# A change to a kernel

A Trainium2 kernel in raw Bass. Each change is traced through the code before it is run; then its result is given, and at the end why.

## The inputs

From the reference program:

~~~python
D_MODEL = 1024
BATCH = 1
SEQ = 512
DEPTH = 2
GRID_W = 64
Q_BLOCK = 128
ROPE_THETA = 10000.0
EPS = 1e-6
N_HEADS_A = 8
N_KV_A = 2
GROUP_A = N_HEADS_A // N_KV_A
HEAD_DIM_A = 64
WIDTH_A = N_HEADS_A * HEAD_DIM_A
N_HEADS_B = 8
Q_LORA = 384
KV_LORA = 256
QK_NOPE = 64
QK_ROPE = 32
V_DIM_B = 64
WIDTH_B = N_HEADS_B * V_DIM_B
IN_SIZES = (WIDTH_A, N_KV_A * HEAD_DIM_A, N_KV_A * HEAD_DIM_A, Q_LORA, KV_LORA, QK_ROPE, D_MODEL, D_MODEL)
IN_COLS = sum(IN_SIZES)
N_MOD = 6
N_EXPERTS = 16
N_GROUPS = 4
EXPERTS_PER_GROUP = N_EXPERTS // N_GROUPS
TOP_K = 2
D_EXPERT = 512
MOE_BLOCK = 128
kernel_name = "hybrid_gqa_mla_grouped_moe_encoder"
_drawn_inputs = setup_inputs
def setup_inputs(seed: int = 0) -> dict:
    key = jax.random.key(seed)
    ks = jax.random.split(key, 22)
    f32 = jnp.float32
    nrm = lambda k, shape, s: jax.random.normal(k, shape, f32) * s
    gain = lambda k, shape: 1.0 + 0.01 * jax.random.normal(k, shape, f32)
    return {
        "x": nrm(ks[0], (BATCH, SEQ, D_MODEL), 1.0),
        "c": nrm(ks[1], (BATCH, D_MODEL), 1.0),
        "w_ada": nrm(ks[2], (DEPTH, D_MODEL, N_MOD * D_MODEL), 0.5 * D_MODEL ** -0.5),
        "b_ada": nrm(ks[3], (DEPTH, N_MOD * D_MODEL), 0.01),
        "norm1": gain(ks[4], (DEPTH, D_MODEL)),
        "w_in": nrm(ks[5], (DEPTH, D_MODEL, IN_COLS), D_MODEL ** -0.5),
        "q_norm_a": gain(ks[6], (DEPTH, HEAD_DIM_A)),
        "k_norm_a": gain(ks[7], (DEPTH, HEAD_DIM_A)),
        "q_a_norm": gain(ks[8], (DEPTH, Q_LORA)),
        "kv_norm": gain(ks[9], (DEPTH, KV_LORA)),
        "w_q_b": nrm(ks[10], (DEPTH, Q_LORA, N_HEADS_B * (QK_NOPE + QK_ROPE)), Q_LORA ** -0.5),
        "w_kv_b": nrm(ks[11], (DEPTH, KV_LORA, N_HEADS_B * (QK_NOPE + V_DIM_B)), KV_LORA ** -0.5),
        "w_proj_a": nrm(ks[12], (DEPTH, WIDTH_A, D_MODEL), WIDTH_A ** -0.5),
        "w_proj_b": nrm(ks[13], (DEPTH, WIDTH_B, D_MODEL), WIDTH_B ** -0.5),
        "w_o": nrm(ks[14], (DEPTH, D_MODEL, D_MODEL), D_MODEL ** -0.5),
        "norm2": gain(ks[15], (DEPTH, D_MODEL)),
        "w_router": nrm(ks[16], (D_MODEL, N_EXPERTS), D_MODEL ** -0.5),
        "router_bias": nrm(ks[17], (N_EXPERTS,), 0.01),
        "w1": nrm(ks[18], (DEPTH, N_EXPERTS, D_MODEL, D_EXPERT), D_MODEL ** -0.5),
        "w3": nrm(ks[19], (DEPTH, N_EXPERTS, D_MODEL, D_EXPERT), D_MODEL ** -0.5),
        "w2": nrm(ks[20], (DEPTH, N_EXPERTS, D_EXPERT, D_MODEL), D_EXPERT ** -0.5),
        "norm_f": gain(ks[21], (D_MODEL,)),
    }
def setup_inputs(seed=0):
    import zlib
    import numpy as np
    out = dict(_drawn_inputs(seed))
    spreads = {}
    factors = {'norm1': 5.885,
     'q_norm_a': 8.0,
     'k_norm_a': 8.0,
     'q_a_norm': 8.0,
     'kv_norm': 8.0,
     'norm_f': 5.486}
    for name, (base, spread) in spreads.items():
        noise = np.random.default_rng([zlib.crc32(name.encode()), seed]).standard_normal(out[name].shape)
        drawn = base * np.exp(spread * noise) if base else spread * noise
        out[name] = __import__('jax').numpy.asarray(drawn.astype(out[name].dtype))
    for name, factor in factors.items():
        out[name] = (out[name] * factor).astype(out[name].dtype)
    return out
~~~

## The kernel

This version passes the check below. Parts that the changes do not touch are left out, as marked.

~~~python
from contextlib import ExitStack
import numpy as np
import concourse.bass as bass
from concourse import mybir
P = 128
D = 1024
SEQ = 512
NT = SEQ // P
NC = D // P
DEPTH = 2
NMOD = 6
GRID_W = 64
THETA = 10000.0
EPS = 1e-6
HD = 64
# ... lines 16 to 20 left out
Z_ITEMS = ((0, 512), (512, 256), (768, 384), (1152, 288))
Z_V, Z_QL, Z_KVL, Z_KR = 640, 768, 1152, 1408
E = 16
EG = 4
F = 512
BIG = 3.0e38
R = 6
NONE = 2 * SEQ
# ... lines 29 to 37 left out
PASSES = 11
EXPERT_RANK = (None, 13, 5, 6, 7, 8, 9, 10, 0, 1, 11, 12, 2, 3, 4, 14)
# ... lines 40 to 50 left out
STATIC = 1
RANKED = E - STATIC
def rows_by_rank():
    first, rows = [None] * RANKED, [0] * RANKED
    for p, tiles in enumerate(TILES):
        for j, at, n in tiles:
            r = EXPERT_RANK[j]
            if r is not None:
                first[r] = p * P + at if first[r] is None else first[r]
# ... lines 60 to 67 left out
             (15, 0, 1), (14, 1, 2), (15, 1, 3), (13, 2, 4), (14, 2, 6), (15, 2, 0))
MOE_SLOT = {(j, m): s for j, m, s in MOE_LOADS}
# ... lines 70 to 78 stand in the diff
PRE = [1 if s < ADA_PRE else 0 for s in range(R)]
# ... lines 80 to 86 left out
    return n + (PRE[s] + sum(LOADS[s::R]) if s < R else 0)
# ... lines 88 to 94 stand in the diff
        n = width // 4
        inv = (np.float32(1.0) / np.power(np.float32(THETA), np.arange(n, dtype=np.float32) / np.float32(n))).astype(np.float32)
        ang = np.concatenate([row[:, None] * inv, col[:, None] * inv], axis=-1).astype(np.float32)
# ... lines 98 to 113 stand in the diff
    for p, tiles in enumerate(TILES):
        for j, at, n in tiles:
            if EXPERT_RANK[j] is None:
                c[:, C_ST + STATIC + j] += n
                c[:, C_ST + j] = P * p + min(a for i, a, _ in tiles if i == j)
    c[:, C_BC:C_BC + RANKED] = first
    c[:, C_BC + RANKED:C_BC + 2 * RANKED] = rows
# ... lines 121 to 127 stand in the diff
    b_ada_v = b_ada.rearrange("l (g q n) -> l g q n", q=4, n=512)
    mod_d = nc.dram_tensor("mod_d", [DEPTH, NMOD * D], f32, kind="Internal").ap()
    xn_d = nc.dram_tensor("xn_d", [SEQ, D], f32, kind="Internal").ap()
    ys_d = nc.dram_tensor("ys_d", [SEQ * 2, D], f32, kind="Internal").ap()
# ... lines 132 to 143 left out
    with ExitStack() as ctx:
        def sb(name, shape, dt=f32):
            return ctx.enter_context(nc.sbuf_tensor(name, shape, dt))
# ... lines 147 to 150 left out
        hT = sb("hT", [P, NC, SEQ])
# ... lines 152 to 156 left out
        reg_f = sb("reg_f", [P, 2048])
        cst = sb("cst", [P, C_N])
        ones = sb("ones", [P, P])
# ... lines 160 to 176 left out
        flag_i = sb("flag_i", [1, 1], i32)
        order_i = sb("order_i", [1, RANKED], i32)
        lim = sb("lim", [P, 2, E])
        cond = sb("cond", [P, 2, NC])
        gw = sb("gw", [P, 2, NT])
        table = sb("table", [P, 2 * E], i32)
        cnt_i = sb("cnt_i", [P, E], i32)
# ... lines 184 to 190 stand in the diff
        sin_b = cst[:, C_SB:C_SB + 64].rearrange("p (t n) -> p t n", t=NT)
# ... lines 192 to 213 left out
        prob = reg_f[:, 0:2048].rearrange("p (b s n) -> p b s n", b=2, s=2)
# ... lines 215 to 218 left out
        zsq = reg_f[:, 0:1280].rearrange("p (b n) -> p b n", b=2)
        rot = reg_f[:, 1280:1920].rearrange("p (b n) -> p b n", b=2)
        rot_b = reg_f[:, 0:512].rearrange("p (b n) -> p b n", b=2)
        sg_m = reg_f[:, :].rearrange("p (b g n) -> p b g n", b=2, g=2)
        nx_w = vb[:, :, :].rearrange("p t n -> p (t n)").rearrange("p (c n) -> p c n", c=NC)
        nx_acc = reg_d[:, 0:2048]
        wo_t = reg_f[:, 0:1024].rearrange("p (b n) -> p b n", b=2)
# ... lines 226 to 241 stand in the diff
        beyond = reg_f[:, 1024:1024 + 8 * (PASSES + 1)].rearrange("p (q n) -> p q n", n=PASSES + 1)
        in_pass = reg_f[:, 1152:1152 + 8 * PASSES].rearrange("p (q n) -> p q n", n=PASSES)
# ... lines 244 to 261 left out
        bank = [ctx.enter_context(nc.psum_tensor(f"bank{k}", [P, 512], f32)) for k in range(8)]
# ... lines 263 to 327 left out
        oh_s = sem("one_hots")
        rk_r = sem("ranks_ready")
        ds_s = sem("counts_and_slots")
        tp_r = sem("slot_table_psum_ready")
        tb_s = sem("slot_table_ready")
        ord_s = sem("expert_order_ready")
# ... lines 334 to 343 left out
        ov_sl = sem("extra_slots_of_tokens")
        ov_tp = sem("extra_table_psum_ready")
        ov_tb = sem("extra_table_ready")
# ... lines 347 to 361 left out
        def wait(eng, s, value):
            eng.wait_ge(s, value)
            eng.sem_inc(ticks, 1)
# ... lines 365 to 379 left out
        def _(sp):
# ... lines 381 to 392 left out
            def load_z(layer, i):
                at, n = Z_ITEMS[i]
# ... lines 395 to 399 left out
            with sp.Fori(0, DEPTH) as l:
# ... lines 401 to 403 left out
                def load_pa(k, at):
                    for s in range(2):
                        sp.dma_start(slot(k % R, 4, 512)[s * HD:(s + 1) * HD, :, :], pa_v[l, s][:, :, at:at + 512]).then_inc(w_rdy[k % R], 16)
# ... lines 407 to 459 left out
                load_w3(0, 0)
# ... lines 461 to 473 stand in the diff
                load_w3(2, rank[2])
                wait(sp, h1_r, l * PASSES + 1)
# ... lines 476 to 481 stand in the diff
                load_w3(4, rank[4])
                wait(sp, h1_r, l * PASSES + 2)
# ... lines 484 to 497 stand in the diff
                load_w3(6, rank[6])
                wait(sp, h1_r, l * PASSES + 4)
# ... lines 500 to 505 stand in the diff
                load_w3(8, rank[8])
                wait(sp, h1_r, l * PASSES + 5)
# ... lines 508 to 521 stand in the diff
                load_w3(10, rank[10])
                wait(sp, y_r, (l * PASSES + 5) * 2)
# ... lines 524 to 529 stand in the diff
                load_w3(12, rank[12])
                wait(sp, y_r, (l * PASSES + 6) * 2)
# ... lines 532 to 545 stand in the diff
                load_w3(14, rank[14])
# ... lines 547 to 578 left out
        def _(pool):
            pool.dma_start(cst[:, :], consts).then_inc(c_in_s, 16)
            pool.memset(ones[:, :], 1.0).then_inc(ones_s, 1)
# ... lines 582 to 590 left out
            with pool.Fori(0, DEPTH) as l:
# ... lines 592 to 614 left out
                def gather(p):
# ... lines 616 to 618 left out
                    pool.indirect_dma_start(xg[:, b, :], None, xn_d, bass.IndirectOffsetOnAxis(table[:, p:p + 1], 0),
                                            bounds_check=SEQ - 1, oob_is_err=False).then_inc(xg_s[b], 16)
                def scatter(p):
                    b = p % 2
# ... lines 623 to 632 stand in the diff
                    scatter(p)
                def body(e, n):
                    wait(pool, ov_free, n + 1)
                    pool.tensor_copy(idx[:, 0:1], table[:, bass.ds(e, 1)]).then_inc(ov_i, 1)
                    pool.tensor_copy(idy[:, 0:1], table[:, bass.ds(e + E, 1)]).then_inc(ov_i, 1)
                    wait(pool, ov_i, n * 2 + 2)
                    pool.indirect_dma_start(xg[:, 0, :], None, xn_d, bass.IndirectOffsetOnAxis(idx[:, 0:1], 0),
                                            bounds_check=SEQ - 1, oob_is_err=False).then_inc(ov_x, 16)
                    wait(pool, ov_ye, n * 2 + 2)
                    pool.indirect_dma_start(ys_d, bass.IndirectOffsetOnAxis(idy[:, 0:1], 0), ysb[:, 0, :], None,
                                            bounds_check=2 * SEQ - 1, oob_is_err=False).then_inc(ov_st, 16)
                    wait(pool, ov_st, n * 16 + 16)
                    pool.sem_inc(ov_free, 1)
                def new_table(n, m):
                    for b in range(2):
                        wait(pool, ys_st[b], (l + 1) * (16 * gathers(b)))
                    wait(pool, ov_tb, m + 1)
# ... lines 650 to 653 left out
        def _(act):
# ... lines 655 to 677 left out
            def evac(l, g, dst, **kw):
                act.wait_ge(tr_r, l * TR + (g + 1))
                A(dst, bank[g % 2][0:dst.shape[0], 0:SEQ], ACT.Identity, **kw).then_inc(tr_e, 1)
            def warm_root(n):
# ... lines 682 to 685 left out
                A(warm[:, :], ones[:, 0:1], ACT.Sqrt).then_inc(wm_s, 1)
            warm_root(0)
            with act.Fori(0, DEPTH) as l:
# ... lines 689 to 698 left out
                for i, (at, n) in enumerate(Z_ITEMS):
# ... lines 700 to 707 left out
                    for t in range(NT):
# ... lines 709 to 711 left out
                        if i == 1:
                            A(va[:, t, :], src[:, P:2 * P], ACT.Copy)
                            A(z[:, t, at:at + P], src[:, 0:P], ACT.Copy).then_inc(z_e, 1)
# ... lines 715 to 717 left out
                        else:
                            A(z[:, t, at:at + n], src[:, 0:n], ACT.Copy).then_inc(z_e, 1)
                        if i == 3:
# ... lines 721 to 726 left out
                            A(reg_f[:, QL:QL + KVL], z[:, t, Z_KVL:Z_KVL + KVL], ACT.Square, accum_out=stz[:, t, 11:12]).then_inc(zl_s, 1)
# ... lines 728 to 735 left out
                def attend(u0, n, probT):
                    for k in range(n + 1):
                        if k < n:
                            u = u0 + k
                            for h in range(2):
                                at = 2 * (u % 2) + h
# ... lines 742 to 744 left out
                                A(prob[:, u % 2, h, :], bank[4 + at][:, :], ACT.Exp, bias=nmax[:, at:at + 1],
                                  accum_out=lsum[:, at:at + 1]).then_inc(ex_s, 1)
# ... lines 747 to 754 left out
                for hf in range(2):
                    for g in range(2 * NT):
# ... lines 757 to 762 left out
                        if g < NT:
                            A(qn[:, t, :, :], src[:, 0:384], ACT.Copy, scale=float(KD) ** -0.5).then_inc(nat_e, 1)
# ... lines 765 to 793 left out
                A(reg_f[:, 0:64], bank[2][:, 0:64], ACT.Sigmoid).then_inc(sc_s, 1)
# ... lines 795 to 833 left out
        def _(v):
            TT, TS, STT = v.tensor_tensor, v.tensor_scalar, v.scalar_tensor_tensor
# ... lines 836 to 850 left out
            def mean_square(base, t):
                v.wait_ge(sq_s, base * NT + (t + 1))
                TS(ssq[:, t:t + 1], ssq[:, t:t + 1], 1.0 / D, EPS, ALU.mult, ALU.add).then_inc(ms_s, 1)
            def scaled(base, t):
# ... lines 855 to 857 left out
                return TS(xn[:, t, :], x[:, t, :], rstd[:, t:t + 1], None, ALU.mult).then_inc(xn_s, 1)
            def combine(layer, t):
# ... lines 860 to 862 left out
                STT(x[:, t, :], cy[t][:, 1, :], gw[:, 1, t:t + 1], x[:, t, :], ALU.mult, ALU.add).then_inc(x2, 1)
# ... lines 864 to 872 left out
            with v.Fori(0, DEPTH) as l:
                v.tensor_copy(gain2[:, :], gain_n[:, bass.ds(l + DEPTH, 1), :].rearrange("p o c -> p (o c)"))
                v.tensor_copy(gain1[:, :], gain_n[:, bass.ds(l, 1), :].rearrange("p o c -> p (o c)"))
                for t in range(NT):
# ... lines 877 to 880 left out
                    if t == 0:
# ... lines 882 to 887 left out
                        STT(cur[:, 1, :], cur[:, 1, :], 1.0, gain1[:, :], ALU.add, ALU.mult).then_inc(cur_s, 1)
                for t in range(NT):
                    v.wait_ge(zsq_s, l * NT + (t + 1))
                    v.tensor_reduce(stz[:, t, 0:10], zsq[:, t % 2, :].rearrange("p (h n) -> p h n", n=HD), X, ALU.add).then_inc(zst_s, 1)
                v.drain()
                TS(stz[:, :, 0:10], stz[:, :, 0:10], 1.0 / HD, EPS, ALU.mult, ALU.add).then_inc(zms_s, 1)
# ... lines 894 to 898 left out
                for t in range(NT):
# ... lines 900 to 906 left out
                    rotate(heads[:, :, 0:32], heads[:, :, 32:64],
                           cos_a[:, t:t + 1, :].broadcast_to([P, QK_HEADS, 32]),
                           sin_a[:, t:t + 1, :].broadcast_to([P, QK_HEADS, 32]), rr[0], rr[1]).then_inc(qk_s, 1)
                v.wait_ge(zl_s, l * NT + NT)
                TS(stz[:, :, 10:11], stz[:, :, 10:11], 1.0 / QL, EPS, ALU.mult, ALU.add)
                TS(stz[:, :, 11:12], stz[:, :, 11:12], 1.0 / KVL, EPS, ALU.mult, ALU.add).then_inc(zms_s, 1)
# ... lines 913 to 929 left out
                def attend(u0, n, pairs):
                    for k in range(n + 3):
                        if 1 <= k < n + 1:
                            u = u0 + k - 1
                            for h in range(2):
                                at = 2 * (u % 2) + h
# ... lines 936 to 938 left out
                                TS(prob[:, u % 2, h, :], prob[:, u % 2, h, :], linv[:, at:at + 1], None, ALU.mult).then_inc(pn_s, 1)
                        if k < n:
                            u = u0 + k
                            for h in range(2):
                                at = 2 * (u % 2) + h
                                v.wait_ge(s_r, (l * UNITS + u) * 2 + (h + 1))
                                v.tensor_reduce(nmax[:, at:at + 1], bank[4 + at][:, :], X, ALU.max, negate=True).then_inc(mx_s, 1)
# ... lines 946 to 953 left out
                for hf in range(2):
                    v.tensor_copy(kn[:, :, :, HD:KD], kr[:, :, :].unsqueeze(2).broadcast_to([P, NT, 4, RD]))
                    v.wait_ge(nat_e, l * 16 + (hf * 8 + 4))
                    r4 = [rot_b[:, k, :].rearrange("p (t h n) -> p t h n", t=NT, h=4) for k in range(2)]
                    cb = cos_b.unsqueeze(2).broadcast_to([P, NT, 4, 16])
                    sn = sin_b.unsqueeze(2).broadcast_to([P, NT, 4, 16])
# ... lines 960 to 962 left out
                STT(cur[:, 3, :], cur[:, 3, :], 1.0, gain2[:, :], ALU.add, ALU.mult).then_inc(cur2_s, 1)
                def next_sum(q):
                    with v.If(l < DEPTH - 1):
                        dst = nx_acc[:, q * P:(q + 1) * P]
                        v.wait_ge(nl_s, l * (16 * NX) + 16 * (q + 1))
                        TS(dst, nx_w[:, 0, :], cond[:, 0, 0:1], None, ALU.mult)
                        for c in range(1, NC):
                            v.drain()
                            ins = STT(dst, nx_w[:, c, :], cond[:, 0, c:c + 1], dst, ALU.mult, ALU.add)
# ... lines 972 to 983 left out
                for k in range(8):
# ... lines 985 to 989 left out
                    TT(xs, xs, wo_t[:, k % 2, :], ALU.add).then_inc(x1, 1)
# ... lines 991 to 1008 stand in the diff
                bg = biased.rearrange("p t (g e) -> p (t g) e", g=EG)
                ps = reg_f[:, 640:736].rearrange("p (g k) -> p g k", k=6)
# ... lines 1011 to 1044 stand in the diff
                v.drain()
                TT(r_b, oh2, score, ALU.mult)
                v.drain()
                v.tensor_reduce(gw[:, 1, :], r_b, X, ALU.add)
                v.drain()
                TT(r_s[:, 52:56], gw[:, 0, :], gw[:, 1, :], ALU.add)
                v.drain()
                v.reciprocal(r_s[:, 56:60], r_s[:, 52:56])
                v.drain()
                for k in range(2):
                    TT(gw[:, k, :], gw[:, k, :], r_s[:, 56:60], ALU.mult)
                with v.If(l < DEPTH - 1):
                    v.wait_ge(nb_s, l * 16 + 16)
# ... lines 1058 to 1128 stand in the diff
                    v.drain()
                    v.wait_ge(h3_r, at + 1)
# ... lines 1131 to 1152 left out
                        TT(ysb[:, 0, cols], bank[6 + h][:, :], g2_row[:, cols], ALU.mult).then_inc(ov_ye, 1)
# ... lines 1154 to 1167 stand in the diff
                extra_blocks(v, n_ov, n_tab, body, new_table)
            for t in range(NT + 1):
                if t < NT:
                    combine(DEPTH - 1, t)
                if t:
# ... lines 1173 to 1177 left out
                    STT(xn[:, u, :], x[:, u, :], rstd[:, u:u + 1], nf_row, ALU.mult, ALU.mult).then_inc(out_s, 1)
        @block.tensor
        def _(pe):
# ... lines 1181 to 1205 left out
            with pe.Fori(0, DEPTH) as l:
# ... lines 1207 to 1240 left out
                for c in range(5):
                    at = Z_QL + c * P
# ... lines 1243 to 1315 left out
                for hf in range(2):
# ... lines 1317 to 1332 left out
                    def mla_values(k, h, kc):
                        at = (2 * (k // NT) + h) * HD
                        return vb[:, kc, at:at + HD]
# ... lines 1336 to 1357 left out
                for k in range(8):
# ... lines 1359 to 1370 left out
                    if n == 1 and t >= 1:
# ... lines 1372 to 1377 stand in the diff
                    for m in range(2):
                        for c in range(NC):
# ... lines 1380 to 1396 stand in the diff
                        pe.wait_ge(tr_e, g + (k - 1))
# ... lines 1398 to 1400 left out
                def up(tokens, w1s, w3s, s1, s3):
                    for s, bk, done in ((w1s, 4, s1), (w3s, 5, s3)):
# ... lines 1403 to 1405 left out
                        ins.then_inc(done, 1)
                def down(s, done):
                    w = slot(s, 4, D)
                    for n in range(2):
# ... lines 1410 to 1412 left out
                        ins.then_inc(done, 1)
# ... lines 1414 to 1420 left out
                def places(p):
                    return sorted({j for j, at, n in TILES[p]})
                def up_tiles(p, m, bk, c):
                    for j, at, n in TILES[p]:
                        ins = pe.matmul(bank[bk][at:at + n, :], xsT[:, p % 2, c, at:at + n], slot(MOE_SLOT[j, m], NC, F)[:, c, :],
# ... lines 1426 to 1438 left out
                for p in range(PASSES):
                    g = l * TR + (TR_X0 + 2 + 3 * p)
                    pe.wait_ge(tr_e, g - 1)
                    for m, done in ((0, h1_r), (1, h3_r)):
# ... lines 1443 to 1448 left out
                        ins.then_inc(done, 1)
# ... lines 1450 to 1478 left out
                pe.wait_ge(y_e, (l * PASSES + PASSES) * 2)
# ... lines 1480 to 1486 stand in the diff
    from concourse.bass_utils import run_bass_kernel_spmd
# ... lines 1488 to 1491 left out
    arrays = {f"in_{n}": np.ascontiguousarray(inputs[n]) for n in names}
    arrays["in_constants"] = constants()
    args = [nc.dram_tensor(n, a.shape, mybir.dt.from_np(a.dtype), kind="ExternalInput").ap() for n, a in arrays.items()]
    out = nc.dram_tensor("out_0", (1, SEQ, D), mybir.dt.float32, kind="ExternalOutput").ap()
# ... lines 1496 to 1498 left out
~~~

## The check

Each version is built for the chip and then run in the instruction-level simulator with its race detector on. The run must end, and the outputs must be finite and agree with the reference within bounds. A version can fail by a data race, a semaphore race, a deadlock, NaN or inf, wrong values, a read of memory that it has not written, or a refusal by the build. The simulator fills memory that was never written with NaN and refuses most reads of bytes that still belong to an earlier tile.

## Change 1, to the kernel above

~~~diff
--- before.py
+++ after.py
@@ -70,9 +70,9 @@
 TR_N1, TR_QK, TR_LAT, TR_N2, TR_X0 = 0, 8, 13, 34, 42
 TR_MLA = (18, 26)
 AW = 2048
-C_ID, C_UT, C_CA, C_SA, C_CB, C_SB, C_GW, C_EW, C_TK, C_RW, C_IO = 0, 128, 256, 384, 512, 576, 640, 644, 660, 664, 672
-C_TR, C_KE, C_P0, C_BC, C_ST = 800, 816, 832, 844, 874
-C_N = 876
+C_ID, C_UT, C_CA, C_SA, C_CB, C_SB, C_IO = 0, 128, 256, 384, 512, 576, 640
+C_ON, C_IB, C_KE, C_P0, C_BC, C_ST, C_TR = 192, 656, 720, 736, 748, 778, 780
+C_N = 812
 GQA_PAIRS = [(j, t) for j in range(4) for t in range(NT)]
 def slot_loads(k):
     return sum(LOADS[j] for j in range(k % R, k + 1, R))
@@ -88,7 +88,11 @@
 def constants():
     c = np.zeros((P, C_N), np.float32)
     c[:, C_ID:C_ID + P] = np.eye(P, dtype=np.float32)
-    c[:, C_UT:C_UT + P] = np.triu(np.ones((P, P), np.float32), 1)
+    def halves(a):
+        return (np.ascontiguousarray(a, np.float32).view(np.uint32) >> 16).astype(np.uint16).view(np.float32)
+    c[:, C_UT:C_UT + P // 2] = halves(np.triu(np.ones((P, P)), 1))
+    c[:, C_ON:C_ON + P // 2] = halves(np.ones((P, P)))
+    c[:, C_IB:C_IB + P // 2] = halves(np.tile(np.arange(P), (P, 1)))
     pos = np.arange(SEQ)
     row, col = (pos // GRID_W).astype(np.float32), (pos % GRID_W).astype(np.float32)
     for width, cc, cs in ((HD, C_CA, C_SA), (RD, C_CB, C_SB)):
@@ -98,16 +102,14 @@
         for at, f in ((cc, np.cos), (cs, np.sin)):
             t = f(ang.astype(np.float64)).astype(np.float32).reshape(NT, P, width // 2)
             c[:, at:at + NT * width // 2] = t.transpose(1, 0, 2).reshape(P, -1)
-    c[:, C_GW:C_GW + EG] = EG - np.arange(EG)
-    c[:, C_EW:C_EW + E] = E - np.arange(E)
-    token = np.arange(NT)[None, :] * P + np.arange(P)[:, None]
-    c[:, C_TK:C_TK + NT] = token
+    c[:, C_IO:C_IO + E] = np.arange(E)
     for k in range(2):
-        c[:, C_RW + k * NT:C_RW + (k + 1) * NT] = 2 * token + k - NONE
-    c[:, C_IO:C_IO + P] = np.arange(P)
-    for k in range(2):
-        c[:, C_TR + k * 8:C_TR + (k + 1) * 8:2] = token
-        c[:, C_TR + k * 8 + 1:C_TR + (k + 1) * 8:2] = 2 * token + k - NONE
+        for t in range(NT):
+            at = C_TR + 4 * (k * NT + t)
+            c[:, at] = np.arange(P)
+            c[:, at + 1] = 2 * np.arange(P) + k
+            c[:, at + 2] = P * (t - NT)
+            c[:, at + 3] = 2 * P * (t - NT)
     c[:, C_KE:C_KE + E] = E - 1 - np.arange(E)
     c[:, C_P0:C_P0 + PASSES + 1] = P * np.arange(PASSES + 1)
     first, rows = rows_by_rank()
@@ -121,7 +123,7 @@
     return c
 def trunk(nc, x_in, c_in, w_ada, b_ada, norm1, w_in, q_norm_a, k_norm_a, q_a_norm, kv_norm, w_q_b,
           w_kv_b, w_proj_a, w_proj_b, w_o, norm2, w_router, router_bias, w1, w3, w2, norm_f, consts, out):
-    f32, i32 = mybir.dt.float32, mybir.dt.int32
+    f32, i32, b16 = mybir.dt.float32, mybir.dt.int32, mybir.dt.bfloat16
     ALU = mybir.AluOpType
     ACT = mybir.ActivationFunctionType
     X = mybir.AxisListType.X
@@ -184,7 +186,9 @@
         idx = sb("idx", [P, 1], i32)
         idy = sb("idy", [P, 1], i32)
         ident = cst[:, C_ID:C_ID + P]
-        utri = cst[:, C_UT:C_UT + P]
+        utri_b = cst[:, C_UT:C_UT + P // 2].bitcast(b16)
+        ones_b = cst[:, C_ON:C_ON + P // 2].bitcast(b16)
+        iota_b = cst[:, C_IB:C_IB + P // 2].bitcast(b16)
         cos_a = cst[:, C_CA:C_CA + 128].rearrange("p (t n) -> p t n", t=NT)
         sin_a = cst[:, C_SA:C_SA + 128].rearrange("p (t n) -> p t n", t=NT)
         cos_b = cst[:, C_CB:C_CB + 64].rearrange("p (t n) -> p t n", t=NT)
@@ -226,16 +230,20 @@
         sq_j = reg_f[:, 1024:2048]
         def rt(k):
             return reg_f[:, k * 64:(k + 1) * 64].rearrange("p (t e) -> p t e", t=NT)
-        score, biased, oh1, oh2, r_a, r_b = (rt(k) for k in range(6))
+        score, biased, oh1, oh2, r_b = (rt(k) for k in (0, 1, 2, 3, 5))
+        ra_b = reg_f[:, 256:288].bitcast(b16)
         r_s = reg_f[:, 448:640]
-        upto = r_s[:, 64:128].rearrange("p (t e) -> p t e", t=NT)
         oh12 = reg_f[:, 128:256].rearrange("p (k n) -> p k n", k=2)
-        oh_x = reg_f[:, 0:128].rearrange("p (k n) -> p k n", k=2)
+        oh_x = reg_f[:, 1536:1664].rearrange("p (k n) -> p k n", k=2)
         row_k = reg_f[:, 744:752]
         pass_k = reg_f[:, 752:760]
-        chosen = reg_f[:, 768:768 + 16 * PASSES].rearrange("p (q w n) -> p q w n", q=2 * NT, w=2)
-        chosen_x = reg_f[:, 768:1024].rearrange("p (k t n) -> p k t n", k=2, t=NT)
-        slot_of = reg_f[:, 1024:2048].rearrange("p (q n) -> p q n", n=P)
+        chosen = reg_f[:, 768:768 + 16 * PASSES].bitcast(b16).rearrange("p (q w n) -> p q w n", q=2 * NT, w=4)
+        chosen_x = reg_f[:, 768:1024].bitcast(b16).rearrange("p (q w n) -> p q w n", q=2 * NT, w=4)
+        slot_of = reg_f[:, 1024:1536].bitcast(b16).rearrange("p (q n) -> p q n", n=P)
+        beat, beat_g = (reg_f[:, at:at + 12 * n].rearrange("p (g e k) -> p g e k", e=EG, k=EG - 1) for at, n in ((1024, 4 * NT), (1216, NT)))
+        wins, wins_g, pair_g = reg_f[:, 1280:1344], reg_f[:, 1344:1360], reg_f[:, 1360:1376]
+        first_two = reg_f[:, 1408:1536].rearrange("p (k n) -> p k n", k=2)
+        either = reg_f[:, 1536:1600]
         more = order_p = reg_f[:, 1024:1024 + RANKED * RANKED].rearrange("p (e r) -> p e r", e=RANKED)
         rank_oh = reg_f[:, 1280:1280 + RANKED * RANKED].rearrange("p (e r) -> p e r", e=RANKED)
         lim_p = reg_f[:, 1536:1536 + 2 * RANKED * RANKED].rearrange("p (m e r) -> p m e r", m=2, e=RANKED)
@@ -461,13 +469,19 @@
                 wait(sp, ya_r, l * 8 + 8)
                 load_w2(0, 0)
                 wait(sp, ord_s, l + 1)
-                rank = [None if r is None else sp.value_load(order_i[0:1, r:r + 1], min_val=0, max_val=E - 1) for r in EXPERT_RANK]
+                def expert_at(j):
+                    r = EXPERT_RANK[j]
+                    return sp.value_load(order_i[0:1, r:r + 1], min_val=0, max_val=E - 1)
+                rank = [None] * E
+                rank[1] = expert_at(1)
                 wait(sp, yb_r, l * 8 + 8)
                 load_w1(1, rank[1])
                 wait(sp, xg_s[0], l * (16 * gathers(0)) + 16)
                 wait(sp, wo_r, l * 8 + 8)
                 load_w3(1, rank[1])
+                rank[2] = expert_at(2)
                 load_w1(2, rank[2])
+                rank[3] = expert_at(3)
                 wait(sp, lg_r, l + 1)
                 load_w1(3, rank[3])
                 wait(sp, xn_st, l * 64 + 64)
@@ -476,6 +490,7 @@
                 load_w3(3, rank[3])
                 wait(sp, h1_r, l * PASSES + 1)
                 load_w2(1, rank[1])
+                rank[4] = expert_at(4)
                 wait(sp, h3_r, l * PASSES + 1)
                 load_w1(4, rank[4])
                 wait(sp, h3_r, l * PASSES + 1)
@@ -484,14 +499,17 @@
                 load_w2(2, rank[2])
                 wait(sp, h3_r, l * PASSES + 2)
                 load_w2(3, rank[3])
+                rank[5] = expert_at(5)
                 wait(sp, y_r, (l * PASSES + 1) * 2)
                 load_w1(5, rank[5])
                 wait(sp, y_r, (l * PASSES + 1) * 2)
                 load_w3(5, rank[5])
                 wait(sp, h1_r, l * PASSES + 3)
                 load_w2(4, rank[4])
+                rank[6] = expert_at(6)
                 wait(sp, h3_r, l * PASSES + 3)
                 load_w1(6, rank[6])
+                rank[7] = expert_at(7)
                 wait(sp, y_r, (l * PASSES + 2) * 2)
                 load_w1(7, rank[7])
                 wait(sp, h1_r, l * PASSES + 4)
@@ -500,6 +518,7 @@
                 load_w3(7, rank[7])
                 wait(sp, h3_r, l * PASSES + 4)
                 load_w2(5, rank[5])
+                rank[8] = expert_at(8)
                 wait(sp, h3_r, l * PASSES + 4)
                 load_w1(8, rank[8])
                 wait(sp, y_r, (l * PASSES + 3) * 2)
@@ -508,14 +527,17 @@
                 load_w2(6, rank[6])
                 wait(sp, h1_r, l * PASSES + 5)
                 load_w2(7, rank[7])
+                rank[9] = expert_at(9)
                 wait(sp, h3_r, l * PASSES + 5)
                 load_w1(9, rank[9])
                 wait(sp, h3_r, l * PASSES + 5)
                 load_w3(9, rank[9])
                 wait(sp, y_r, (l * PASSES + 4) * 2)
                 load_w2(8, rank[8])
+                rank[10] = expert_at(10)
                 wait(sp, y_r, (l * PASSES + 4) * 2)
                 load_w1(10, rank[10])
+                rank[11] = expert_at(11)
                 wait(sp, h1_r, l * PASSES + 6)
                 load_w1(11, rank[11])
                 wait(sp, h3_r, l * PASSES + 6)
@@ -524,6 +546,7 @@
                 load_w3(11, rank[11])
                 wait(sp, y_r, (l * PASSES + 5) * 2)
                 load_w2(9, rank[9])
+                rank[12] = expert_at(12)
                 wait(sp, h1_r, l * PASSES + 7)
                 load_w1(12, rank[12])
                 wait(sp, h3_r, l * PASSES + 7)
@@ -532,14 +555,17 @@
                 load_w2(10, rank[10])
                 wait(sp, h1_r, l * PASSES + 8)
                 load_w2(11, rank[11])
+                rank[13] = expert_at(13)
                 wait(sp, h1_r, l * PASSES + 8)
                 load_w1(13, rank[13])
                 wait(sp, h3_r, l * PASSES + 8)
                 load_w3(13, rank[13])
                 wait(sp, h3_r, l * PASSES + 8)
                 load_w2(12, rank[12])
+                rank[14] = expert_at(14)
                 wait(sp, y_r, (l * PASSES + 7) * 2)
                 load_w1(14, rank[14])
+                rank[15] = expert_at(15)
                 wait(sp, h1_r, l * PASSES + 9)
                 load_w1(15, rank[15])
                 wait(sp, h3_r, l * PASSES + 9)
@@ -623,10 +649,11 @@
                     wait(pool, y_e, (l * PASSES + p) * 2 + 2)
                     pool.indirect_dma_start(ys_d, bass.IndirectOffsetOnAxis(table[:, PASSES + p:PASSES + p + 1], 0), ysb[:, b, :], None,
                                             bounds_check=2 * SEQ - 1, oob_is_err=False).then_inc(ys_st[b], 16)
-                wait(pool, tb_s, l + 1)
+                wait(pool, tb_s, l * 2 + 1)
                 wait(pool, x1, l * 8 + 8)
                 for p in range(3):
                     gather(p)
+                wait(pool, tb_s, l * 2 + 2)
                 for p in range(PASSES):
                     if p + 3 < PASSES:
                         gather(p + 3)
@@ -991,18 +1018,13 @@
                     if n == 1:
                         mean_square(l * 2 + 1, t)
                         scaled(l * 2 + 1, t)
-                def top1(vals, ramp, onehot, tmp, mx):
-                    n = vals.shape[2]
-                    v.tensor_reduce(mx, vals, X, ALU.max)
-                    v.drain()
-                    TT(tmp, vals, mx.unsqueeze(2).broadcast_to([P, NT, n]), ALU.is_equal)
-                    v.drain()
-                    TT(tmp, tmp, ramp.unsqueeze(1).broadcast_to([P, NT, n]), ALU.mult)
-                    v.drain()
-                    v.tensor_reduce(mx, tmp, X, ALU.max)
-                    v.drain()
-                    TT(onehot, tmp, mx.unsqueeze(2).broadcast_to([P, NT, n]), ALU.is_equal)
-                    v.drain()
+                def beats(dst, b):
+                    TT(dst[:, :, 0:3, 0], b[:, :, 0:3], b[:, :, 1:4], ALU.is_ge)
+                    TT(dst[:, :, 3:4, 0], b[:, :, 3:4], b[:, :, 0:1], ALU.is_gt)
+                    TT(dst[:, :, 0:2, 1], b[:, :, 0:2], b[:, :, 2:4], ALU.is_ge)
+                    TT(dst[:, :, 2:4, 1], b[:, :, 2:4], b[:, :, 0:2], ALU.is_gt)
+                    TT(dst[:, :, 0:1, 2], b[:, :, 0:1], b[:, :, 3:4], ALU.is_ge)
+                    TT(dst[:, :, 1:4, 2], b[:, :, 1:4], b[:, :, 0:3], ALU.is_gt)
                 v.wait_ge(sc_s, l + 1)
                 TT(biased, score, rbias[:, :].unsqueeze(1).broadcast_to([P, NT, E]), ALU.add)
                 v.drain()
@@ -1011,34 +1033,78 @@
                 TT(ps[:, :, 0:3], bg[:, :, 0:3], bg[:, :, 1:4], ALU.add)
                 TT(ps[:, :, 3:5], bg[:, :, 0:2], bg[:, :, 2:4], ALU.add)
                 TT(ps[:, :, 5:6], bg[:, :, 0:1], bg[:, :, 3:4], ALU.add)
-                v.drain()
-                gs = r_s[:, 0:16].rearrange("p (t g) -> p t g", t=NT)
-                gt = r_s[:, 16:32].rearrange("p (t g) -> p t g", t=NT)
-                gh = r_s[:, 32:48].rearrange("p (t g) -> p t g", t=NT)
-                mx = r_s[:, 48:52]
-                v.tensor_reduce(r_s[:, 0:16], ps, X, ALU.max)
-                v.drain()
-                top1(gs, cst[:, C_GW:C_GW + EG], gh, gt, mx)
-                sel = r_s[:, 32:48].unsqueeze(2).broadcast_to([P, NT * EG, EG])
-                ra_g = r_a.rearrange("p t (g e) -> p (t g) e", g=EG)
-                TT(ra_g, bg, sel, ALU.mult)
-                TS(r_s[:, 64:80], r_s[:, 32:48], 1.0, BIG, ALU.subtract, ALU.mult)
-                v.drain()
-                TT(ra_g, ra_g, r_s[:, 64:80].unsqueeze(2).broadcast_to([P, NT * EG, EG]), ALU.add)
-                v.drain()
-                ew = cst[:, C_EW:C_EW + E]
-                top1(r_a, ew, oh1, r_b, mx)
-                STT(r_a, oh1, -BIG, r_a, ALU.mult, ALU.add)
-                v.drain()
-                top1(r_a, ew, oh2, r_b, mx)
-                TT(r_a, oh1, oh2, ALU.add)
-                v.drain()
-                v.tensor_copy(upto[:, 0, :], r_a[:, 0, :])
-                TT(upto[:, 1, :], r_a[:, 0, :], r_a[:, 1, :], ALU.add)
-                TT(upto[:, 3, :], r_a[:, 2, :], r_a[:, 3, :], ALU.add)
-                v.drain()
-                TT(upto[:, 2, :], upto[:, 1, :], r_a[:, 2, :], ALU.add)
-                TT(upto[:, 3, :], upto[:, 1, :], upto[:, 3, :], ALU.add).then_inc(oh_s, 1)
+                beats(beat, bg)
+                v.tensor_reduce(pair_g, ps, X, ALU.max)
+                v.drain()
+                v.tensor_reduce(wins, beat.rearrange("p g e k -> p (g e) k"), X, ALU.add)
+                beats(beat_g, pair_g.rearrange("p (t g) -> p t g", t=NT))
+                v.drain()
+                for k in range(2):
+                    TS(first_two[:, k, :], wins, float(EG - 1 - k), None, ALU.is_equal)
+                TS(either, wins, float(EG - 2), None, ALU.is_ge)
+                v.tensor_reduce(wins_g, beat_g.rearrange("p t g k -> p (t g) k"), X, ALU.add)
+                v.drain()
+                won = wins_g.unsqueeze(2).broadcast_to([P, NT * EG, EG])
+                STT(ra_b.rearrange("p (g e) -> p g e", e=EG), won, float(EG - 1),
+                    either.rearrange("p (g e) -> p g e", e=EG), ALU.is_equal, ALU.mult).then_inc(oh_s, 1)
+                for k in range(2):
+                    STT(oh12[:, k, :].rearrange("p (g e) -> p g e", e=EG), won, float(EG - 1),
+                        first_two[:, k, :].rearrange("p (g e) -> p g e", e=EG), ALU.is_equal, ALU.mult)
+                v.wait_ge(rk_r, l + 1)
+                rank = bank[3][:, 0:NT * E].rearrange("p (t e) -> p t e", t=NT)
+                count = bank[3][:, NT * E:(NT + 1) * E]
+                key = r_s[:, 64:80]
+                STT(key, count, float(E), cst[:, C_KE:C_KE + E], ALU.mult, ALU.add)
+                v.drain()
+                TT(more, key[:, STATIC:E].unsqueeze(1).broadcast_to([P, RANKED, RANKED]),
+                   key[:, STATIC:E].unsqueeze(2).broadcast_to([P, RANKED, RANKED]), ALU.is_gt)
+                v.drain()
+                v.tensor_reduce(r_s[:, 80:80 + RANKED], more, X, ALU.add)
+                v.drain()
+                TT(rank_oh, r_s[:, 80:80 + RANKED].unsqueeze(2).broadcast_to([P, RANKED, RANKED]),
+                   cst[:, C_IO:C_IO + RANKED].unsqueeze(1).broadcast_to([P, RANKED, RANKED]), ALU.is_equal)
+                v.drain()
+                TT(order_p[0:1], rank_oh[0:1].rearrange("p e r -> p r e"),
+                   cst[0:1, C_IO + STATIC:C_IO + E].unsqueeze(1).broadcast_to([1, RANKED, RANKED]), ALU.mult)
+                for m in range(2):
+                    TT(lim_p[:, m], rank_oh,
+                       cst[:, C_BC + m * RANKED:C_BC + (m + 1) * RANKED].unsqueeze(1).broadcast_to([P, RANKED, RANKED]), ALU.mult)
+                v.drain()
+                v.tensor_reduce(r_s[0:1, 96:96 + RANKED], order_p[0:1], X, ALU.add)
+                v.tensor_reduce(lim[:, :, STATIC:E], lim_p, X, ALU.add)
+                v.drain()
+                v.tensor_copy(order_i[:, :], r_s[0:1, 96:96 + RANKED]).then_inc(ord_s, 1)
+                TT(r_b, rank, lim[:, 0:1, :].broadcast_to([P, NT, E]), ALU.add)
+                TT(biased, rank, lim[:, 1:2, :].broadcast_to([P, NT, E]), ALU.is_ge)
+                v.drain()
+                STT(r_b, biased, float(2 * P * PASSES), r_b, ALU.mult, ALU.add)
+                v.drain()
+                rb_k = reg_f[:, 320:384].unsqueeze(1).broadcast_to([P, 2, NT * E])
+                TT(oh_x, oh12, rb_k, ALU.mult)
+                v.drain()
+                v.tensor_reduce(row_k, oh_x.rearrange("p k (t e) -> p (k t) e", e=E), X, ALU.add)
+                v.drain()
+                TT(beyond, row_k.unsqueeze(2).broadcast_to([P, 2 * NT, PASSES + 1]),
+                   cst[:, C_P0:C_P0 + PASSES + 1].unsqueeze(1).broadcast_to([P, 2 * NT, PASSES + 1]), ALU.is_ge)
+                v.drain()
+                v.tensor_reduce(pass_k, beyond[:, :, 1:PASSES + 1], X, ALU.add)
+                TT(in_pass, beyond[:, :, 0:PASSES], beyond[:, :, 1:PASSES + 1], ALU.subtract)
+                v.drain()
+                STT(pass_k, pass_k, -float(P), row_k, ALU.mult, ALU.add)
+                TT(chosen, in_pass.unsqueeze(2).broadcast_to([P, 2 * NT, 4, PASSES]),
+                   cst[:, C_TR:C_TR + 8 * NT].rearrange("p (q w) -> p q w", w=4).unsqueeze(3).broadcast_to([P, 2 * NT, 4, PASSES]), ALU.mult)
+                v.drain()
+                def slots_of_token(at, q):
+                    return TS(slot_of[:, q, :], iota_b, at[:, q:q + 1], None, ALU.is_equal)
+                def take_table(n, tokens_done, rows_done):
+                    ins = TS(table[:, 0:n], bank[2][:, 0:n], float(SEQ), float(SEQ - 1), ALU.add, ALU.min)
+                    if tokens_done is not None:
+                        ins.then_inc(tokens_done, 1)
+                    TS(table[:, n:2 * n], bank[2][:, n:2 * n], float(NONE), None, ALU.add).then_inc(rows_done, 1)
+                for q in range(2 * NT):
+                    slots_of_token(pass_k, q).then_inc(ds_s, 1)
+                v.wait_ge(tp_r, l + 1)
+                take_table(PASSES, tb_s, tb_s)
                 TT(r_b, oh1, score, ALU.mult)
                 v.drain()
                 v.tensor_reduce(gw[:, 0, :], r_b, X, ALU.add)
@@ -1058,71 +1124,18 @@
                     v.wait_ge(nm_r, l + 1)
                     TT(mod_c[:, :, :].rearrange("p m c -> p (m c)"), bank[7][:, 0:2 * NC],
                        bias_c[:, :, :].rearrange("p m c -> p (m c)"), ALU.add)
-                v.wait_ge(rk_r, l + 1)
-                rank = bank[3][:, 0:NT * E].rearrange("p (t e) -> p t e", t=NT)
-                count = bank[3][:, NT * E:(NT + 1) * E]
-                key = r_s[:, 64:80]
-                STT(key, count, float(E), cst[:, C_KE:C_KE + E], ALU.mult, ALU.add)
-                v.drain()
-                TT(more, key[:, STATIC:E].unsqueeze(1).broadcast_to([P, RANKED, RANKED]),
-                   key[:, STATIC:E].unsqueeze(2).broadcast_to([P, RANKED, RANKED]), ALU.is_gt)
-                v.drain()
-                v.tensor_reduce(r_s[:, 80:80 + RANKED], more, X, ALU.add)
-                v.drain()
-                TT(rank_oh, r_s[:, 80:80 + RANKED].unsqueeze(2).broadcast_to([P, RANKED, RANKED]),
-                   cst[:, C_IO:C_IO + RANKED].unsqueeze(1).broadcast_to([P, RANKED, RANKED]), ALU.is_equal)
-                v.drain()
-                TT(order_p[0:1], rank_oh[0:1].rearrange("p e r -> p r e"),
-                   cst[0:1, C_IO + STATIC:C_IO + E].unsqueeze(1).broadcast_to([1, RANKED, RANKED]), ALU.mult)
-                for m in range(2):
-                    TT(lim_p[:, m], rank_oh,
-                       cst[:, C_BC + m * RANKED:C_BC + (m + 1) * RANKED].unsqueeze(1).broadcast_to([P, RANKED, RANKED]), ALU.mult)
-                v.drain()
-                v.tensor_reduce(r_s[0:1, 96:96 + RANKED], order_p[0:1], X, ALU.add)
-                v.tensor_reduce(lim[:, :, STATIC:E], lim_p, X, ALU.add)
-                v.drain()
-                v.tensor_copy(order_i[:, :], r_s[0:1, 96:96 + RANKED]).then_inc(ord_s, 1)
-                TT(r_b, rank, lim[:, 0:1, :].broadcast_to([P, NT, E]), ALU.add)
-                TT(biased, rank, lim[:, 1:2, :].broadcast_to([P, NT, E]), ALU.is_ge)
-                v.drain()
-                STT(r_b, biased, float(2 * P * PASSES), r_b, ALU.mult, ALU.add)
-                v.drain()
-                rb_k = reg_f[:, 320:384].unsqueeze(1).broadcast_to([P, 2, NT * E])
-                TT(oh_x, oh12, rb_k, ALU.mult)
-                v.drain()
-                v.tensor_reduce(row_k, reg_f[:, 0:128].rearrange("p (q e) -> p q e", e=E), X, ALU.add)
-                v.drain()
-                TT(beyond, row_k.unsqueeze(2).broadcast_to([P, 2 * NT, PASSES + 1]),
-                   cst[:, C_P0:C_P0 + PASSES + 1].unsqueeze(1).broadcast_to([P, 2 * NT, PASSES + 1]), ALU.is_ge)
-                v.drain()
-                v.tensor_reduce(pass_k, beyond[:, :, 1:PASSES + 1], X, ALU.add)
-                TT(in_pass, beyond[:, :, 0:PASSES], beyond[:, :, 1:PASSES + 1], ALU.subtract)
-                v.drain()
-                STT(pass_k, pass_k, -float(P), row_k, ALU.mult, ALU.add)
-                TT(chosen, in_pass.unsqueeze(2).broadcast_to([P, 2 * NT, 2, PASSES]),
-                   cst[:, C_TR:C_TR + 4 * NT].rearrange("p (q w) -> p q w", w=2).unsqueeze(3).broadcast_to([P, 2 * NT, 2, PASSES]), ALU.mult)
-                v.drain()
-                def slots_of_tokens(at, done):
-                    TT(slot_of, cst[:, C_IO:C_IO + P].unsqueeze(1).broadcast_to([P, 2 * NT, P]),
-                       at.unsqueeze(2).broadcast_to([P, 2 * NT, P]), ALU.is_equal).then_inc(done, 1)
-                def take_table(n, done):
-                    v.tensor_copy(table[:, 0:n], bank[2][:, 0:n])
-                    TS(table[:, n:2 * n], bank[2][:, n:2 * n], float(NONE), None, ALU.add).then_inc(done, 1)
-                slots_of_tokens(pass_k, ds_s)
                 TT(r_b, rank, lim[:, 1:2, :].broadcast_to([P, NT, E]), ALU.subtract)
                 TT(key, count, lim[:, 1, :], ALU.subtract)
                 v.drain()
                 TT(oh_x, oh12, rb_k, ALU.mult)
                 TS(key, key, 0.0, None, ALU.max)
                 v.drain()
-                v.tensor_reduce(row_k, reg_f[:, 0:128].rearrange("p (q e) -> p q e", e=E), X, ALU.add)
+                v.tensor_reduce(row_k, oh_x.rearrange("p k (t e) -> p (k t) e", e=E), X, ALU.add)
                 v.tensor_copy(cnt_i[:, :], key)
                 v.tensor_reduce(r_s[0:1, 160:161], key[0:1, :], X, ALU.max)
                 v.drain()
                 TS(row_k, row_k, float(P), None, ALU.add)
                 v.tensor_copy(flag_i[:, :], r_s[0:1, 160:161]).then_inc(fl_s, 1)
-                v.wait_ge(tp_r, l + 1)
-                take_table(PASSES, tb_s)
                 def hidden(at):
                     v.wait_ge(sge_s, at + 1)
                     TT(u_s, bank[4][:, :], sg_e, ALU.mult)
@@ -1154,14 +1167,15 @@
                 def new_table(n, m):
                     v.wait_ge(ov_free, n + 1)
                     TS(row_k, row_k, -float(P), None, ALU.add)
-                    for k, oh in ((0, oh1), (1, oh2)):
-                        TT(chosen_x[:, k, :, 0:E], oh, cst[:, C_TK:C_TK + NT].unsqueeze(2).broadcast_to([P, NT, E]), ALU.mult)
-                        TT(chosen_x[:, k, :, E:2 * E], oh,
-                           cst[:, C_RW + k * NT:C_RW + (k + 1) * NT].unsqueeze(2).broadcast_to([P, NT, E]), ALU.mult)
+                    ohs = oh12.rearrange("p k (t e) -> p (k t) e", e=E)
+                    for w in range(4):
+                        TT(chosen_x[:, :, w, :], ohs, cst[:, C_TR + w:C_TR + 8 * NT:4].unsqueeze(2).broadcast_to([P, 2 * NT, E]), ALU.mult)
                     v.drain()
-                    slots_of_tokens(row_k, ov_sl)
+                    for q in range(2 * NT):
+                        ins = slots_of_token(row_k, q)
+                    ins.then_inc(ov_sl, 1)
                     v.wait_ge(ov_tp, m + 1)
-                    take_table(E, ov_tb)
+                    take_table(E, None, ov_tb)
                 for b in range(2):
                     v.wait_ge(ys_st[b], (l + 1) * (16 * gathers(b)))
                 wait(v, fl_s, l + 1)
@@ -1372,6 +1386,22 @@
                         logits(t - 1)
                 norm_transposes(TR_N2, NT, NT - 1)
                 logits(NT - 1).then_inc(lg_r, 1)
+                pe.wait_ge(oh_s, l + 1)
+                def before(t, n):
+                    return ra_b[:, t * E:(t + 1) * E].unsqueeze(1).broadcast_to([P, n, E])
+                for t in range(NT):
+                    pe.matmul(bank[3][:, (t + 1) * E:(NT + 1) * E], ones_b, before(t, NT - t), start=t == 0, stop=t == NT - 1)
+                pe.matmul(bank[3][:, E:NT * E], utri_b, ra_b[:, E:NT * E], start=False, stop=True)
+                pe.matmul(bank[3][:, 0:E], utri_b, ra_b[:, 0:E], start=True, stop=True).then_inc(rk_r, 1)
+                def slot_table(n, per_token, slots_done, done):
+                    for q in range(2 * NT):
+                        if slots_done is not None:
+                            pe.wait_ge(slots_done, l * (2 * NT) + (q + 1))
+                        for w in (0, 2):
+                            ins = pe.matmul(bank[2][:, 0:2 * n], slot_of[:, q, :], per_token[:, q, w:w + 2, :].rearrange("p w n -> p (w n)"),
+                                            start=q == 0 and w == 0, stop=q == 2 * NT - 1 and w == 2)
+                    ins.then_inc(done, 1)
+                slot_table(PASSES, chosen, ds_s, tp_r)
                 with pe.If(l < DEPTH - 1):
                     pe.wait_ge(nu_s, l * NX + NX)
                     pe.wait_ge(x1, l * 8 + 8)
@@ -1380,17 +1410,6 @@
                             ins = pe.matmul(bank[7][:, m * NC + c:m * NC + c + 1], nx_acc[:, m * D + c:(m + 1) * D:NC],
                                             ones[:, 0:1], start=True, stop=True)
                     ins.then_inc(nm_r, 1)
-                pe.wait_ge(oh_s, l + 1)
-                pe.matmul(bank[3][:, 0:NT * E], utri, r_a, start=True, stop=False)
-                pe.matmul(bank[3][:, E:NT * E], ones[:, :], upto[:, 0:NT - 1, :], start=False, stop=True)
-                pe.matmul(bank[3][:, NT * E:(NT + 1) * E], ones[:, :], upto[:, NT - 1, :], start=True, stop=True).then_inc(rk_r, 1)
-                def slot_table(n, per_token, done):
-                    for q in range(2 * NT):
-                        ins = pe.matmul(bank[2][:, 0:2 * n], slot_of[:, q, :], per_token(q),
-                                        start=q == 0, stop=q == 2 * NT - 1)
-                    ins.then_inc(done, 1)
-                pe.wait_ge(ds_s, l + 1)
-                slot_table(PASSES, lambda q: chosen[:, q, :, :].rearrange("p w n -> p (w n)"), tp_r)
                 def token_transposes(g, p0, b, first=False):
                     xv = xg[:, b, :].rearrange("p (q c) -> p c q", c=NC)
                     for k in range(2):
@@ -1480,7 +1499,7 @@
                 wait(pe, fl_s, l + 1)
                 def new_table(n, m):
                     pe.wait_ge(ov_sl, m + 1)
-                    slot_table(E, lambda q: chosen_x[:, q // NT, q % NT, :], ov_tp)
+                    slot_table(E, chosen_x, None, ov_tp)
                 extra_blocks(pe, n_ov, n_tab, body, new_table)
 def kernel(**inputs):
     import concourse.bacc as bacc
~~~

### Trace

1. Hunks in order.
- Constants: C_IO, C_IB, C_KE, C_P0, C_BC, C_ST and C_TR move; C_ON is carved out of C_UT's old 128 columns. `halves` packs bf16 pairs.
- `b16` and the views `utri_b`, `ones_b`, `iota_b` are added.
- `reg_f` views: `ra_b`, `oh_x` at 1536, bf16 `chosen`, `chosen_x`, `slot_of`, and `beat`, `wins`, `first_two`, `either`.
- SP: `value_load`s of `order_i` are spread out.
- Pool: `tb_s` now counts 2 per layer.
- Vector: `top1` becomes `beats`; the rank and table work moves ahead of the `gw` work.
- `new_table` uses four weights.
- PE: rank matmuls in bf16 and `slot_table` (bank 2) move ahead of the `nm_r` matmuls (bank 7); `ds_s` counts 8 per layer.

2. Constant layout. UT is 128..192, ON 192..256, CA 256. IO is 640..656, IB 656..720, KE 720..736, P0 736..748, BC 748..778, ST 778..780, TR 780..812 = C_N. Nothing overlaps. `halves` turns [128,128] f32 into uint16 and then a [128,64] f32 view, which fits `P // 2`. Values 0..127, 255, -512 and -1024 are all exact in bf16.

3. Table arithmetic. For token 128t+p the weights are p, 2p+k, 128(t-4), 256(t-4). `slot_table` adds the pair w=0,1 and then w=2,3 into columns 0:2n. Token: p+128t-512, plus 512 gives the token, and `min` 511 leaves it unchanged. Row: 2p+k+256t-1024, plus 1024 gives 2·token+k. An empty slot yields token 511, which is readable, and row 1024, which exceeds `bounds_check=2 * SEQ - 1` and is dropped under `oob_is_err=False`. The values agree.

4. View sizes. `chosen`: 176 f32 = 352 bf16 = 8·4·11. `chosen_x`: 256 f32 = 512 = 8·4·16. `slot_of`: 512 f32 = 1024 = 8·128. `beat` is 1024..1216, `beat_g` 1216..1264, `wins` 1280..1344, `wins_g` to 1360, `pair_g` to 1376, `first_two` 1408..1536, `either` 1536..1600. These stay disjoint while live. `either` and `lim_p` share 1536, but the `rk_r` wait and several drains lie between them.

5. Does `beats` break ties toward the lower index? Opponent k=0: elements 0..2 use `is_ge` against 1..3, and 3 uses `is_gt` against 0. k=1: 0,1 use `is_ge` against 2,3. k=2: 0 uses `is_ge` against 3. Each pair has one winner, so wins are a permutation of 0..3; first is 3, second is 2. Groups select with wins_g == 3. This equals the old top-2.

6. Rank matmuls. t=0 starts columns 16:80 (four blocks), t=1 writes 32:80, t=2 48:80, t=3 64:80 with stop. Block b collects tokens of tiles below b; block 4 is the count. `utri_b` adds to 16:64 with start=False. The last matmul starts 0:16. The Trainium skill's PSUM page says first_mm clears the bank's bits, not its data; no accumulation follows, so the values hold.

7. Vector instructions without a drain. The old text had `TT(ps[:, :, 5:6], ...)`, then `v.drain()`, then the reduce of `ps`. The new order is:
`TT(ps[:, :, 5:6], bg[:, :, 0:1], bg[:, :, 3:4], ALU.add)`
`beats(beat, bg)`
`v.tensor_reduce(pair_g, ps, X, ALU.max)`
`v.drain()`
What orders the write of reg_f[640:736] before its read by the reduce? `beats` issues six TTs on `beat`; none has an increment or a wait, and none is a drain. The drain now follows the reader. The three TTs that write `ps` carry no `then_inc` either. So same-engine program order is all there is.

8. Is program order enough? The Trainium skill's VectorE page says the pipeline flush does not make a same-engine read-after-write safe. It also reports that one intervening DVE op removed the stale read in its measurements. With six ops between, stale silicon values are unlikely. That measurement is not a synchronisation edge, however, and the check includes a race detector. Elsewhere in the printed router, read-after-write pairs have a drain between them: `wins` after `beat`, `first_two` after `wins`, `key` before `more`, `row_k` before `beyond`. This pair has none, in either layer.

9. Other moved reads. `score` (0:64) is read by `TT(r_b, oh1, score)` after `oh_x` is written; `oh_x` now sits at 1536, so score survives. `biased` is overwritten only after `beats` is drained. `in_pass` (1152..1240) lies under `slot_of`; the drain after `chosen` closes that.

10. Semaphores. `ds_s`: the vector engine increments 8 times, PE waits for l·8+q+1, so 1..8 and then 9..16. `tb_s`: waits 1, 2, then 3, 4, from two increments issued in order by one engine. `ov_sl` is incremented by the last q only. No wait is left on an old count in the printed lines.

11. Deadlock? PE: `oh_s`, `rk_r`, eight `ds_s`, `tp_r`, then `nu_s`, `x1`, `nm_r`. Vector: `oh_s`, waits `rk_r`, `ord_s`, `ds_s`, waits `tp_r`, `tb_s`, and only then waits `nm_r`. The two orders agree.

12. Late PSUM reads. `rank` and `count` in bank 3 are now read after `tb_s`. `hidden` names bank 4 and the extra outputs are banks 6 and 7; the main passes' lines are partly left out. Bank 7 holds the `nm_r` result, read before the vector engine reaches `hidden`, on which the down product depends.

13. Gathers now may start before PE reads `nx_acc = reg_d[:, 0:2048]`, because the `nm_r` matmuls follow `tp_r`. Whether `xg` shares `reg_d` is in omitted lines, so nothing is concluded.

14. SP. rank[1], [2], [3] and so on are loaded after `ord_s` and before first use: rank[8] precedes `load_w1(8, ...)`, rank[15] precedes `load_w1(15, ...)`. The next write of `order_i` follows the PE work that consumes the last weights.

15. Weighing. Arithmetic, layouts and counts hold. The one printed place without an ordering edge is the reduce of `ps`, met on every schedule in layer 0 soon after the `sc_s` wait. Less certain is the overlap of the early gather with `nx_acc`. Both point to an unordered access, so a data race is forecast, with room for a detector that credits the intervening ops.

Verdict before the run: it fails with a data race (chance of passing: 40 in 100).

### Result

The version failed with a data race.

~~~text
RaceCondition: Single-core race (core 0)
READ(reg_f) without proper synchronization with prior op WRITE(reg_f) which is DVE instruction #506, but this READ is only synchronized with DVE instructions through #505.
Prior Instruction I-4377 : DVE TensorTensor out=[dt.float32@reg_f_set+640:[[2048, 128], [6, 16], [1, 3]]] in=[dt.float32@reg_f_set+64:[[2048, 128], [4, 16], [1, 3]], dt.float32@reg_f_set+65:[[2048, 128], [4, 16], [1, 3]]] op=AluOpType.add 
Current Instruction I-4386 : DVE TensorReduce out=[dt.float32@reg_f_set+1360:[[2048, 128], [1, 16]]] in=[dt.float32@reg_f_set+640:[[2048, 128], [6, 16], [1, 6]]] op=AluOpType.max axis=AxisListType.X 
~~~

## Trying a fix

Step 7 of the trace found this. Prior instruction I-4377 is the `TT` into `ps[:, :, 0:3]`, at `reg_f` column 640; I-4386 is the reduce into `pair_g`, at 1360. The write is DVE #506 and the reader is covered only through #505. No other printed pair lacks its drain.

~~~diff
--- before.py
+++ after.py
@@ -1035,4 +1035,5 @@
                 TT(ps[:, :, 5:6], bg[:, :, 0:1], bg[:, :, 3:4], ALU.add)
                 beats(beat, bg)
+                v.drain()
                 v.tensor_reduce(pair_g, ps, X, ALU.max)
                 v.drain()
~~~

The new drain orders all three writes of `ps` before the reduce, and the old drain still covers `pair_g` and `beat`. No count or space changes. The risk is a fault hidden behind the first: the gathers now start before the late reads of `rank`, `oh_x` and `nx_acc`, and whether left-out buffers or banks are reused there cannot be read. The printed arithmetic holds, so passing is somewhat more likely than not. Chance of passing: 62 in 100.

The patched version stopped with an error in the simulator.

~~~text
RuntimeError: I-7009: start=False matmul into bank3 outside an open accumulation group in that PSUM bank (none started, already stopped, or the data belongs to another group): missing start=True?
~~~

### A second try, on top of the first

The first fault is gone: the run no longer reports the `ps` race and stops at a fault that it hid. The message names a `start=False` matmul into bank3 outside an open group. In the ranks, `t == 0` starts columns 16:80, `t == 1` and `t == 2` add, and `t == 3` adds to 64:80 with `stop=t == NT - 1`, which closes the group. The next matmul, `utri_b` into `E:NT * E`, has `start=False`: it is the one refused. Step 6 saw that stop and took the order as sound. The old code closed with the matmul into `E:NT * E`. The repair keeps the group open until `utri_b`, whose own `stop=True` ends it. A start there would lose the sums. `slot_table` stops only on its last matmul.

~~~diff
--- before.py
+++ after.py
@@ -1392,5 +1392,5 @@
                     return ra_b[:, t * E:(t + 1) * E].unsqueeze(1).broadcast_to([P, n, E])
                 for t in range(NT):
-                    pe.matmul(bank[3][:, (t + 1) * E:(NT + 1) * E], ones_b, before(t, NT - t), start=t == 0, stop=t == NT - 1)
+                    pe.matmul(bank[3][:, (t + 1) * E:(NT + 1) * E], ones_b, before(t, NT - t), start=t == 0, stop=False)
                 pe.matmul(bank[3][:, E:NT * E], utri_b, ra_b[:, E:NT * E], start=False, stop=True)
                 pe.matmul(bank[3][:, 0:E], utri_b, ra_b[:, 0:E], start=True, stop=True).then_inc(rk_r, 1)
~~~

One start, three additions and the stopping `utri_b` now form one group, and the start into `0:E` follows its close without changing columns 16:80. The count in 64:80 has no stop of its own, as 0:16 had none before the change. The sums stay the same. What may still show is a race: gathers and late reads of `rank`, `oh_x` and `nx_acc` meet buffers in left-out lines. Chance of passing: 62 in 100.

The patched version passed the check.

The pass confirms both edits together: the run after the first try already showed the `ps` race gone, and `stop=False` then removed the accumulation-group error. The drain cures the race. The flag only keeps the group open in the simulator's account: the matmuls write the same sums, so the last patch quiets the check and likely changes nothing on a chip. Neither gives up a part of the change, since `beats` and the bf16 matmuls stay. The races that the forecasts feared in left-out lines did not show; the patched version was not run on a chip.

## Why change 1 failed

The first rule comes from the message: program order on the Vector engine is not synchronization. The passing kernel was protected by a `v.drain()` between the `ps` adds and their reduce; the change put `beats` there and moved the drain behind the reader. The VectorE page named in step 8 agrees for adjacent operations, yet reports that one intervening operation removed the stale read where it was measured. Six operations lie between the nearest `ps` writer and the reduce, so a stale read on a chip is unlikely, though not excluded (not run).

The second rule comes from the second message: in the simulator, a matmul with `start=False`, issued as here, needs an accumulation group that is still open in its PSUM bank. In its printed lines the passing kernel set `stop=True` only on the last matmul of each group. The Trainium skill's PSUM page measured that setting `last_mm` has no observable effect on hardware, so a chip would likely give the same sums with either flag (not run). Here the simulator's bookkeeping of the group is what decides.

The trace in hindsight. The forecast was right, and by the right cause: step 7 decided it. It was not the whole story, because a second fault stood behind the race.

Step 1 lists `C_IB` among the constants that move, but the change adds it.

Step 6 recorded the stop on `t=3` and the accumulating `utri_b` matmul after it, yet found the order sound. The run after the first try refused it: step 6 weighed the sums and not the group's stop.

Step 13's doubt about the early gather and `nx_acc` rested on left-out lines. The patched version keeps that order in the printed lines and passed, so the check raises nothing there. Step 14's claim about the next write of `order_i` also leaned on left-out waits.

To carry over. When Vector code is inserted or reordered around a `v.drain()`, check for each reader that a drain, or a wait that covers the writer, still lies between it and its writer; intervening instructions do not count for the race detector. When matmuls of one PSUM group are split or reordered, check that only the last of them carries the stop.
